# A change to a kernel

A Trainium2 kernel in Tile. Each change is traced through the code before it is run; then its result is given, and at the end why.

## The inputs

From the reference program:

~~~python
D_MODEL = 2048
BATCH = 1
SEQ = 256
DEPTH = 1
ATT_HEADS = 8
ATT_KV_HEADS = 2
HEAD_DIM = 128
IDX_HEADS = 8
IDX_DIM = 64
TOPK_MAX = 256
Q_BLOCK = 128
ROPE_THETA = 10000.0
ATT_SCALE = HEAD_DIM ** -0.5
IDX_SCALE = (IDX_HEADS * IDX_DIM) ** -0.5
HG_HEADS = 8
HG_KEY_DIM = 128
HG_VAL_DIM = 128
HG_CHUNK = 64
N_GROUPS = 4
EXPERTS_PER_GROUP = 8
N_EXPERTS = N_GROUPS * EXPERTS_PER_GROUP
EXPERT_FF = D_MODEL // 4
EPS = 1e-6
IN_SPLITS = (ATT_HEADS * HEAD_DIM, ATT_KV_HEADS * HEAD_DIM, ATT_KV_HEADS * HEAD_DIM,
             IDX_HEADS * IDX_DIM, IDX_DIM, IDX_HEADS,
             HG_HEADS * HG_KEY_DIM, HG_HEADS * HG_KEY_DIM, HG_HEADS * HG_VAL_DIM, HG_HEADS * HG_VAL_DIM,
             D_MODEL, D_MODEL)
IN_WIDTH = sum(IN_SPLITS)
kernel_name = 'hybrid_dsa_hgrn2_hmoe_block'
_first_inputs = setup_inputs
_narrow_inputs = setup_inputs
~~~

The reference program's inputs, by name, type and shape:

~~~text
x: float32 [1, 256, 2048]
c: float32 [1, 2048]
positions: int32 [1, 256]
w_ada: float32 [1, 2048, 12288]
b_ada: float32 [1, 12288]
g_norm1: float32 [1, 2048]
w_in: float32 [1, 2048, 10312]
g_head: float32 [1, 8, 128]
hg_lower_bounds: float32 [2, 1024]
w_attn_up: float32 [1, 1024, 2048]
w_hgrn_up: float32 [1, 1024, 2048]
w_out: float32 [1, 2048, 2048]
g_norm2: float32 [1, 2048]
w_router_group: float32 [1, 2048, 4]
b_router_group: float32 [1, 4]
w_router_expert: float32 [1, 2048, 32]
b_router_expert: float32 [1, 32]
w_exp_gate: float32 [1, 32, 2048, 512]
w_exp_up: float32 [1, 32, 2048, 512]
w_exp_down: float32 [1, 32, 512, 2048]
g_final: float32 [2048]
~~~

## The kernel

This version passes the check below. Parts that the changes do not touch are left out, as marked.

~~~python
from contextlib import ExitStack
import numpy as np
import concourse.bass as bass
from concourse import mybir
F32 = mybir.dt.float32
F32R = mybir.dt.float32r
I32 = mybir.dt.int32
AF = mybir.ActivationFunctionType
OP = mybir.AluOpType
AX = mybir.AxisListType
PSUM = bass.MemoryType.PSUM
D = 2048
S = 256
KT = D // 128
EPS = 1e-6
ATT_SCALE = 128 ** -0.5
IDX_SCALE = 512 ** -0.5
TOPK = 64
NEG = -1.0e30
LOWEST = -3.0e38
TAKEN = -3.3e38
C_HQ, C_HF, C_HI, C_HOG, C_GA, C_GH = 2120, 3144, 4168, 5192, 6216, 8264
N_EXP, CAP, FF = 32, 64, 512
FIRST_GROUPS = ((0, 1), (1, 3), (4, 5), (9, 7))
FIRST_STEPS, PRODUCT_STEPS = 2, 1
ADA_SKIP = 9
SH1, SC1, GT1, SH2, SC2, GT2 = range(6)
ADA_ORDER = [(part, j) for part in (SC2, SH2, GT1, GT2) for j in range(KT)]
OUT_CHUNKS = tuple((512 * i, 512) for i in range(4))
GATE2_ROWS = ((), (), (0, 1), (2, 3))
FIRST_COLS = [(0, 512), (512, 512), (1024, 512), (1536, 292), (1828, 292), (2120, 512), (2632, 512),
              (C_HF, 512), (C_HI, 512), (C_HF + 512, 512), (C_HI + 512, 512)]
GATHERS = (2, 2) + (4,) * 7
DOWN_CHUNKS = OUT_CHUNKS
LAST_CHUNKS = DOWN_CHUNKS[:3] + ((1536, 256), (1792, 256))
R2, XG = 6, 18
RING, T2 = 5, 18
def _two_pi():
    parts, rest = [], 2 * np.pi
    for _ in range(2):
        m, e = np.frexp(rest)
        p = float(np.ldexp(np.floor(m * 4096), e - 12))
        parts.append(p)
        rest -= p
    return parts + [float(np.float32(rest))]
TWO_PI = _two_pi()
K_ID, K_IOTA, K_KEEP = 0, 128, 192
K_U, K_V, K_SU, K_NC, K_INV, K_CH, K_N = 192, 320, 448, 576, 704, 800, 802
def constants():
    k = np.zeros((128, K_N), np.float32)
    i = np.arange(128)
    same = (i[:, None] // 64) == (i[None, :] // 64)
    k[:, K_ID:K_ID + 128] = np.eye(128)
    k[:, K_U:K_U + 128] = same & (i[:, None] <= i[None, :])
    k[:, K_V:K_V + 128] = same & (i[:, None] > i[None, :])
    k[:, K_SU:K_SU + 128] = i[:, None] < i[None, :]
    k[:, K_NC:K_NC + 128] = i[None, :] > i[:, None]
    for c0, dim in ((K_INV, 128), (K_INV + 64, 64)):
        k[:, c0:c0 + dim // 2] = np.power(np.float32(10000.0), -np.arange(0, dim, 2, dtype=np.float32) / np.float32(dim))
    k[:, K_IOTA:K_IOTA + 64] = np.arange(64)
    k[:, K_CH] = i < 64
    k[:, K_CH + 1] = i >= 64
    return k
def pieces(j0, nk):
    n = -(-nk // 4)
    for i in range(n):
        a, b = nk * i // n, nk * (i + 1) // n
        yield j0 + a, b - a
def _blocks():
    for j0, nk in FIRST_GROUPS:
        for c0, n in FIRST_COLS:
            for j, m in pieces(j0, nk):
                yield "w_in", j, m, c0, n
    taken = {c0 for c0, _ in FIRST_COLS}
    for c0 in range(C_HF, C_GH + D, 512):
        if c0 not in taken:
            for q in range(4):
                yield "w_in", 4 * q, 4, c0, 512
    for name, nk in (("w_attn_up", 8), ("w_hgrn_up", 8), ("w_out", 16)):
        for c0, n in OUT_CHUNKS:
            for q in range(nk // 4):
                yield name, 4 * q, 4, c0, n
PLACES = {}
_end = {}
for _a, _j, _m, _c, _n in _blocks():
    PLACES[_a, _j, _c, _n] = _a, _end.get(_a, 0), [128, _m, _n]
    _end[_a] = _end.get(_a, 0) + 128 * _m * _n
def packed(arrays):
    out = {n: np.empty(size, np.float32) for n, size in _end.items()}
    for (name, j, c, n), (_, off, shape) in PLACES.items():
        m = shape[1]
        w = arrays[name][0, 128 * j:128 * (j + m), c:c + n].reshape(m, 128, n)
        out[name][off:off + 128 * m * n] = w.transpose(1, 0, 2).reshape(-1)
    out["w_ada"] = np.ascontiguousarray(arrays["w_ada"][0].T)
    for name in ("w_exp_gate", "w_exp_up"):
        out[name] = np.ascontiguousarray(arrays[name][0].reshape(N_EXP, 4, 4, 128, FF).transpose(0, 1, 3, 2, 4))
    out["w_exp_down"] = np.ascontiguousarray(
        arrays["w_exp_down"][0].reshape(N_EXP, 4, 128, 4, 512).transpose(0, 3, 2, 1, 4))
    return out
class Block:
    def __init__(self, nc, tc, a):
        self.nc, self.tc, self.a = nc, tc, a
        with ExitStack() as ctx:
            self.ctx = ctx
            self.cst = ctx.enter_context(tc.tile_pool(name="cst", bufs=1))
            self.big = ctx.enter_context(tc.tile_pool(name="big", bufs=1))
            self.psum = ctx.enter_context(tc.tile_pool(name="ps", bufs=1, space=PSUM))
            self.n = 0
            self.sec = "a"
            with tc.tile_pool(name="dense", bufs=1, reuse_waits="tile") as self.dn:
                self.prepare()
                self.side = [self.attention(), self.hgrn()]
                self.first_columns()
                self.middle_columns()
                self.merge()
                self.project()
            with tc.tile_pool(name="moe", bufs=1, reuse_waits="tile") as self.moe:
                self.experts()
    def name(self, s):
        self.n += 1
        return f"{self.sec}_{s}{self.n}"
    def t8(self, shape, dt=F32):
        return self.big.tile(shape, dt, name=self.name("t8"), tag="t8", bufs=8)
    def t2(self, shape, dt=F32, tag="t2"):
        return self.dn.tile(shape, dt, name=self.name("t2"), tag=tag, bufs=T2)
    def t1(self, shape, dt=F32):
        return self.dn.tile(shape, dt, name=self.name("t1"), tag="t1", bufs=6)
    def sm(self, shape, dt=F32):
        n = int(np.prod(shape[1:]))
        return self.dn.tile(shape, dt, name=self.name("sm"), tag="sm" if n <= 32 else "smm", bufs=40 if n <= 32 else 8)
    def keep(self, shape, dt=F32):
        return self.cst.tile(shape, dt, name=self.name("c"))
    def keepd(self, shape, dt=F32):
        return self.dn.tile(shape, dt, name=self.name("d"))
    def step(self, n=1):
        sec = self.sec
        for _ in range(n):
            while self.side:
                try:
                    next(self.side[0])
                    break
                except StopIteration:
                    self.side.pop(0)
        self.sec = sec
    def acc(self):
        return self.psum.tile([128, 512], F32, name=self.name("acc"), tag="acc", bufs=4)
    def misc(self):
        return self.psum.tile([128, 512], F32, name=self.name("ps"), tag="misc", bufs=4)
    def unit(self, key):
        array, off, shape = PLACES[key]
        t = self.big.tile(shape, F32, name=self.name("u"), tag="ring", bufs=RING)
        n = int(np.prod(shape[1:]))
        self.nc.sync.dma_start(t.rearrange("p a b -> p (a b)"),
                               self.a[array][off:off + 128 * n].rearrange("(p n) -> p n", n=n))
        return t
    def rsqrt(self, v, n):
        nc = self.nc
        sh = self.sm([128, 32], I32)
        nc.vector.tensor_scalar(sh[:, :n], v.bitcast(I32), 1, None, op0=OP.logical_shift_right)
        yi = self.sm([128, 32], I32)
        nc.vector.tensor_scalar(yi[:, :n], sh[:, :n], -1.0, float(0x5F3759DF), op0=OP.mult, op1=OP.add)
        y = yi.bitcast(F32)[:, :n]
        t, u = self.sm([128, 32]), self.sm([128, 32])
        for third in (True, False):
            nc.vector.tensor_mul(t[:, :n], y, v)
            nc.vector.tensor_mul(t[:, :n], t[:, :n], y)
            if third:
                nc.vector.tensor_scalar(t[:, :n], t[:, :n], -1.0, 1.0, op0=OP.mult, op1=OP.add)
                nc.vector.tensor_scalar(u[:, :n], t[:, :n], 0.375, 0.5, op0=OP.mult, op1=OP.add)
                nc.vector.tensor_mul(t[:, :n], t[:, :n], u[:, :n])
                nc.vector.scalar_tensor_tensor(y, t[:, :n], 1.0, y, op0=OP.add, op1=OP.mult)
            else:
                nc.vector.tensor_scalar(t[:, :n], t[:, :n], -0.5, 1.5, op0=OP.mult, op1=OP.add)
                nc.vector.tensor_mul(y, y, t[:, :n])
        return y
    def mean_eps(self, ss, n):
        v = self.sm([128, 32])
        self.nc.vector.tensor_scalar(v[:, :ss.shape[-1]], ss, 1.0 / n, EPS, op0=OP.mult, op1=OP.add)
        return v[:, :ss.shape[-1]]
    def split_psum(self, ps, hi, lo, scale=1.0):
        nc = self.nc
        nc.scalar.activation(hi, ps, AF.Copy, scale=scale)
        if scale == 1.0:
            nc.vector.tensor_sub(lo, ps, hi.bitcast(F32))
        else:
            nc.vector.scalar_tensor_tensor(lo, ps, scale, hi.bitcast(F32), op0=OP.mult, op1=OP.subtract)
    def split_w(self, raw, n):
        nc = self.nc
        m = raw.shape[1]
        hi = self.dn.tile([128, m, n], F32R, name=self.name("wr"), tag="wr", bufs=3)
        lo = self.dn.tile([128, m, n], F32R, name=self.name("wl"), tag="wl", bufs=3)
        nc.scalar.activation(hi, raw, AF.Copy)
        nc.vector.tensor_sub(lo, raw, hi.bitcast(F32))
        return hi, lo
    def product(self, src, nk, c0, n, left, ps):
        nc = self.nc
        m = 1024 // n
        for u in range(nk // (2 * m)):
            raw = self.unit((src, 2 * m * u, c0, n))
            for q in range(2):
                hi, lo = self.split_w(raw[:, m * q:m * q + m, :], n)
                for jj in range(m):
                    j = m * (2 * u + q) + jj
                    for t in range(2):
                        lr, ll = left(j, t)
                        self.three(ps[t][:, :n], lr, ll, hi[:, jj, :], lo[:, jj, :], j == 0, j == nk - 1)
            self.next_ada()
            self.step(PRODUCT_STEPS)
    def three(self, out, lr, ll, hi, lo, start, stop):
        mm = self.nc.tensor.matmul
        mm(out, lr, hi, start=start, stop=False)
        mm(out, lr, lo, start=False, stop=False)
        mm(out, ll, hi, start=False, stop=stop)
    def prepare(self):
        self.sec = "pre"
        nc, a = self.nc, self.a
        q = nc.gpsimd
        k = self.keep([128, K_KEEP])
        kd = self.keepd([128, K_N - K_KEEP])
        self.ca = self.keepd([128, D])
        nc.sync.dma_start(self.ca, a["c"].to_broadcast([128, D]))
        nc.sync.dma_start(k, a["consts"][:, 0:K_KEEP])
        self.xt = []
        for t in range(2):
            x = self.t8([128, D])
            nc.sync.dma_start(x, a["x"][0, t * 128:(t + 1) * 128, :])
            self.xt.append(x)
        rows = self.dn.tile([128, 128], F32, name="rows")
        nc.scalar.dma_start(rows[0:96], a["b_ada"].rearrange("o (r f) -> (o r) f", f=128))
        nc.scalar.dma_start(rows[96:112], a["g_norm1"].rearrange("o (r f) -> (o r) f", f=128))
        nc.scalar.dma_start(rows[112:128], a["g_norm2"].rearrange("o (r f) -> (o r) f", f=128))
        q.dma_start(kd, a["consts"][:, K_KEEP:])
        grow = self.dn.tile([16, 128], F32, name="grow")
        q.dma_start(grow, a["g_final"].rearrange("(r f) -> r f", f=128))
        self.k, self.grow = k, grow
        self.ident = k[:, K_ID:K_ID + 128]
        self.U, self.V, self.SU, self.NC = [kd[:, i - K_KEEP:i - K_KEEP + 128] for i in (K_U, K_V, K_SU, K_NC)]
        self.inv = kd[:, K_INV - K_KEEP:K_INV - K_KEEP + 96]
        self.half = kd[:, K_CH - K_KEEP:K_CH - K_KEEP + 2]
        posi = self.keepd([128, 2], I32)
        q.dma_start(posi, a["positions"].rearrange("o (t p) -> (o p) t", p=128))
        self.posi = posi
        ones = self.keep([128, 128])
        nc.vector.memset(ones, 1.0)
        self.ones = ones
        nc.scalar.activation(self.ca, self.ca, AF.Silu)
        self.mod = [self.keep([128, 16]) if part in (SH2, SC2) else self.keepd([128, 16]) for part in range(6)]
        self.ada_i, self.ada_call = 0, 0
        cols = self.keep([128, 128])
        ps = self.misc()
        nc.tensor.transpose(ps[:, :128], rows, self.ident)
        nc.vector.tensor_copy(cols, ps[:, :128])
        self.cols = cols
        self.bsc = self.keepd([128, 32])
        nc.vector.tensor_scalar(self.bsc[:, :16], cols[:, 16:32], 1.0, None, op0=OP.add)
        nc.vector.tensor_scalar(self.bsc[:, 16:], cols[:, 64:80], 1.0, None, op0=OP.add)
    def first_norm(self):
        nc = self.nc
        self.yT = [self.t8([128, 8, 256]) for _ in range(2)]
        s1 = self.sm([128, 2])
        ss = self.sm([128, 4])
        scr = self.misc()
        for c in range(4):
            nc.scalar.activation(scr, self.xt[0][:, c * 512:(c + 1) * 512], AF.Square, accum_out=ss[:, c:c + 1])
        nc.vector.tensor_tensor_reduce(self.yT[1].rearrange("p a b -> p (a b)"), self.xt[1], self.xt[1], 1.0, 0.0, OP.mult,
                                       OP.add, s1[:, 1:2])
        nc.vector.tensor_reduce(s1[:, 0:1], ss, axis=AX.X, op=OP.add)
        r = self.rsqrt(self.mean_eps(s1, D), 2)
        dg = []
        for t in range(2):
            dg.append(self.t1([128, 128]))
            nc.scalar.activation(dg[t], self.ident, AF.Copy, scale=r[:, t:t + 1])
        for g in range(4):
            for t in range(2):
                ps = self.misc()
                for i in range(4):
                    j = 4 * g + i
                    nc.tensor.matmul(ps[:, i * 128:(i + 1) * 128], self.xt[t][:, j * 128:(j + 1) * 128], dg[t],
                                     start=True, stop=True)
                nc.scalar.activation(self.yT[g // 2][:, (g % 2) * 4:(g % 2) * 4 + 4, t * 128:(t + 1) * 128],
                                     ps.rearrange("p (i q) -> p i q", i=4), AF.Copy)
    def lower_bounds(self):
        self.sec = "lb"
        nc, a = self.nc, self.a
        lb = []
        for r in range(2):
            x = self.keepd([8, 128])
            nc.sync.dma_start(x, a["hg_lower_bounds"][r:r + 1, :].rearrange("o (h d) -> (o h) d", d=128))
            lb.append(x)
        mx = self.t1([8, 128])
        nc.vector.tensor_max(mx, lb[0], lb[1])
        for x in lb:
            nc.vector.tensor_sub(x, x, mx)
            nc.scalar.activation(x, x, AF.Exp)
        nc.vector.tensor_add(mx, lb[0], lb[1])
        nc.vector.reciprocal(mx, mx)
        nc.vector.tensor_mul(mx, mx, lb[0])
        nc.vector.tensor_scalar(lb[0], mx, 0.5, 0.5, op0=OP.mult, op1=OP.add)
        nc.vector.tensor_scalar(lb[1], mx, -0.5, 0.5, op0=OP.mult, op1=OP.add)
        ps = self.misc()
        for i in range(2):
            nc.tensor.transpose(ps[:, 8 * i:8 * i + 8], lb[i], self.ident[:8, :8])
        self.lbc = self.keepd([128, 16])
        nc.vector.tensor_copy(self.lbc, ps[:, 0:16])
        ps = self.misc()
        nc.tensor.transpose(ps[:, :16], self.grow, self.ident[:16, :16])
        self.gfin = self.keep([128, 16])
        nc.vector.tensor_copy(self.gfin, ps[:, :16])
    def ada(self, part, j):
        w = self.big.tile([128, D], F32, name=self.name("u"), tag="ring", bufs=RING)
        r = 128 * (KT * part + j)
        self.nc.sync.dma_start(w, self.a["w_ada"][r:r + 128, :])
        return lambda: self.nc.vector.tensor_tensor_reduce(w, w, self.ca, 1.0, 0.0, OP.mult, OP.add, self.mod[part][:, j:j + 1])
    def next_ada(self):
        self.ada_call += 1
        if self.ada_i < len(ADA_ORDER) and self.ada_call % ADA_SKIP:
            self.ada(*ADA_ORDER[self.ada_i])()
            self.ada_i += 1
    def gate_rows(self, part, b, out):
        nc = self.nc
        f = slice(4 * b, 4 * b + 4)
        col = self.sm([128, 4])
        nc.vector.tensor_add(col, self.mod[part][:, f], self.cols[:, KT * part:KT * part + KT][:, f])
        dg = self.t2([128, 512])
        for i in range(4):
            nc.scalar.activation(dg[:, i * 128:(i + 1) * 128], self.ident, AF.Copy, scale=col[:, i:i + 1])
        ps = self.misc()
        nc.tensor.matmul(ps, self.ones, dg, start=True, stop=True)
        nc.scalar.activation(out, ps, AF.Copy)
    def first_columns(self):
        self.sec = "first"
        nc, a = self.nc, self.a
        cols = FIRST_COLS
        z = [[None] * len(cols) for _ in range(2)]
        self.og = [[None] * 2 for _ in range(2)]
        self.f = [[None] * 2 for _ in range(2)]
        self.v = [[None] * 2 for _ in range(2)]
        groups = FIRST_GROUPS
        last = len(groups) - 1
        todo = [[(part, j) for j in range(j0, j0 + nk) for part in (SC1, SH1)] for j0, nk in groups]
        def features(g):
            j0, nk = groups[g]
            f = slice(j0, j0 + nk)
            G = self.sm([128, nk, 2])
            nc.vector.tensor_add(G[:, :, 0], self.mod[SC1][:, f], self.bsc[:, f])
            nc.vector.tensor_mul(G[:, :, 0], G[:, :, 0], self.cols[:, 96 + j0:96 + j0 + nk])
            nc.vector.tensor_add(G[:, :, 1], self.mod[SH1][:, f], self.cols[:, f])
            rest = []
            for i in range(nk):
                j = j0 + i
                h = self.t1([128, 256])
                hr, hl = self.hr[j // 8][:, j % 8, :], self.hl[j // 8][:, j % 8, :]
                nc.scalar.activation(h, self.yT[j // 8][:, j % 8, :], AF.Identity, scale=G[:, i, 0:1], bias=G[:, i, 1:2])
                nc.scalar.activation(hr, h, AF.Copy)
                rest.append((hl, h, hr))
            for hl, h, hr in rest:
                nc.vector.tensor_sub(hl, h, hr.bitcast(F32))
        def column(g, c):
            (j0, nk), (c0, n) = groups[g], cols[c]
            acc = [self.acc(), self.acc()]
            for u0, m in pieces(j0, nk):
                raw = self.unit(("w_in", u0, c0, n))
                for q in range(0, m, 2):
                    hi, lo = self.split_w(raw[:, q:min(q + 2, m), :], n)
                    for jj in range(min(2, m - q)):
                        j = u0 + q + jj
                        for t in range(2):
                            lr, ll = self.left_h(j, t)
                            self.three(acc[t][:, :n], lr, ll, hi[:, jj, :], lo[:, jj, :], j == j0, j == j0 + nk - 1)
            return acc
        def add(g, c, acc):
            c0, n = cols[c]
            for t in range(2):
                if g == 0:
                    if c >= 7:
                        z[t][c] = zh[t][:, c - 7, :]
                    elif n == 512:
                        z[t][c] = self.t2([128, 512])
                    else:
                        z[t][c] = self.zi[t][:, c0 - 1536:c0 - 1536 + n]
                    nc.scalar.activation(z[t][c], acc[t][:, :n], AF.Copy)
                else:
                    nc.vector.tensor_add(z[t][c], z[t][c], acc[t][:, :n])
        with self.tc.manual_schedule():
            blocks = [self.ada(*block) for block in todo[0]]
            self.first_norm()
            self.hr = [self.t8([128, 8, 256], F32R) for _ in range(2)]
            self.hl = [self.t8([128, 8, 256], F32R) for _ in range(2)]
            self.zi = [self.dn.tile([128, 584], F32, name=self.name("zi"), tag="zi", bufs=2) for _ in range(2)]
            zh = [self.t8([128, 4, 512]) for _ in range(2)]
            for sums in blocks:
                sums()
            features(0)
            before, blocks = None, []
            for g in range(last):
                ahead, k = todo[g + 1], len(cols) - 2
                for c in range(len(cols)):
                    acc = column(g, c)
                    fetched = [self.ada(*block) for block in ahead[len(ahead) * c // k:len(ahead) * (c + 1) // k]]
                    for sums in blocks:
                        sums()
                    blocks = fetched
                    if before:
                        add(*before)
                    if c == len(cols) - 1:
                        features(g + 1)
                    before = g, c, acc
            add(*before)
        self.zq = [z[t][0:2] for t in range(2)]
        self.zkv = [z[t][2] for t in range(2)]
        self.ziq = [self.zi[t][:, 0:512] for t in range(2)]
        self.zik = [self.zi[t][:, 512:584] for t in range(2)]
        self.sq = [z[t][5:7] for t in range(2)]
        for c in range(len(cols)):
            add(last, c, column(last, c))
            if 5 <= c <= 6:
                for t in range(2):
                    self.gate2(z[t][c], z[t][c], self.t2([128, 512]))
            if c > 4:
                self.step(FIRST_STEPS)
            if c == 0:
                self.lower_bounds()
                self.router_weights()
            if c in (7, 9):
                self.forget(c // 9, [z[t][c] for t in range(2)])
            if c in (8, 10):
                for t in range(2):
                    self.v[t][c // 10] = z[t][c]
    def forget(self, hh, z):
        nc = self.nc
        AB = []
        for i in range(2):
            ps = self.misc()
            self.spread(self.lbc[:, 8 * i + 4 * hh:8 * i + 4 * hh + 4], ps)
            x = self.t2([128, 512])
            nc.scalar.activation(x, ps, AF.Copy)
            AB.append(x)
        A, B = AB
        for t in range(2):
            f = z[t]
            nc.scalar.activation(f, f, AF.Tanh, scale=0.5)
            nc.vector.tensor_mul(f, f, B)
            nc.vector.tensor_add(f, f, A)
            self.f[t][hh] = f
    def left_h(self, j, t):
        s = slice(t * 128, (t + 1) * 128)
        return self.hr[j // 8][:, j % 8, s], self.hl[j // 8][:, j % 8, s]
    def rope_tables(self):
        self.sec = "rt"
        nc = self.nc
        self.cos, self.sin = [], []
        for t in range(2):
            pf = self.sm([128, 1])
            nc.vector.tensor_copy(pf, self.posi[:, t:t + 1])
            ang = self.t1([128, 96])
            nc.vector.tensor_scalar(ang, self.inv, pf, None, op0=OP.mult)
            ni = self.t1([128, 96], I32)
            nf = self.t1([128, 96])
            nc.vector.tensor_scalar(nf, ang, float(1.0 / (2 * np.pi)), None, op0=OP.mult)
            nc.vector.tensor_copy(ni, nf)
            nc.vector.tensor_copy(nf, ni)
            for part in TWO_PI:
                nc.vector.scalar_tensor_tensor(ang, nf, -part, ang, op0=OP.mult, op1=OP.add)
            nc.vector.tensor_scalar(ang, ang, float(np.float32(np.pi)), -float(np.float32(np.pi)), op0=OP.min, op1=OP.max)
            sin = self.keepd([128, 96])
            cos = self.keepd([128, 96])
            nc.scalar.activation(sin, ang, AF.Sin)
            nc.vector.scalar_tensor_tensor(nf, ang, -1.0, ang, op0=OP.mult, op1=OP.max)
            nc.vector.tensor_scalar(nf, nf, -1.0, float(np.pi / 2), op0=OP.mult, op1=OP.add)
            nc.scalar.activation(cos, nf, AF.Sin)
            self.cos.append(cos)
            self.sin.append(sin)
    def rope(self, z, heads, half, t, c0):
        nc = self.nc
        n = heads * 2 * half
        v = z.rearrange("p (h two d) -> p h two d", two=2, d=half)
        tc_ = self.t2([128, n])
        ts_ = self.t2([128, n])
        vc = tc_.rearrange("p (h two d) -> p h two d", two=2, d=half)
        vs = ts_.rearrange("p (h two d) -> p h two d", two=2, d=half)
        cos = self.cos[t][:, c0:c0 + half]
        sin = self.sin[t][:, c0:c0 + half]
        b = [128, heads, 2, half]
        nc.vector.tensor_mul(vc, v, cos[:, None, None, :].to_broadcast(b))
        nc.vector.tensor_mul(vs, v, sin[:, None, None, :].to_broadcast(b))
        nc.vector.tensor_sub(v[:, :, 0, :], vc[:, :, 0, :], vs[:, :, 1, :])
        nc.vector.tensor_add(v[:, :, 1, :], vc[:, :, 1, :], vs[:, :, 0, :])
    def attention(self):
        self.sec = "att"
        nc = self.nc
        self.rope_tables()
        self.sec = "att"
        ncf = self.NC
        late = self.keepd([128, 128], I32)
        nc.vector.tensor_copy(late, ncf)
        low = self.keepd([128, 128])
        nc.vector.memset(low, LOWEST)
        neg = self.keepd([128, 128])
        nc.vector.memset(neg, NEG)
        yield
        self.sec = "att"
        ikT = self.keepd([128, 256])
        iqT = []
        for t in range(2):
            ik2 = self.t1([128, 128])
            self.rope(self.zik[t][:, 0:64], 1, 32, t, 64)
            nc.vector.tensor_copy(ik2[:, 0:64], self.zik[t][:, 0:64])
            nc.vector.tensor_copy(ik2[:, 64:128], self.zik[t][:, 0:64])
            ps = self.misc()
            nc.tensor.transpose(ps[:, :128], ik2, self.ident)
            nc.scalar.activation(ikT[:, t * 128:(t + 1) * 128], ps[:, :128], AF.Copy)
        for t in range(2):
            self.rope(self.ziq[t], 8, 32, t, 64)
            ps = self.misc()
            for i in range(4):
                nc.tensor.transpose(ps[:, i * 128:(i + 1) * 128], self.ziq[t][:, i * 128:(i + 1) * 128], self.ident)
            q = self.t2([128, 512])
            nc.scalar.activation(q, ps, AF.Copy)
            iqT.append(q)
            yield
            self.sec = "att"
        bias = []
        for t in range(2):
            nk = 128 * (t + 1)
            w = self.sm([128, 8])
            nc.vector.tensor_scalar(w, self.zik[t][:, 64:72], float(np.float32(IDX_SCALE)), None, op0=OP.mult)
            sc = self.t1([128, 256])
            for h in range(8):
                p0 = 64 * (h % 2)
                ps = self.misc()
                nc.tensor.matmul(ps[:, :nk], iqT[t][p0:p0 + 64, (h // 2) * 128:(h // 2 + 1) * 128],
                                 ikT[p0:p0 + 64, :nk], start=True, stop=True)
                r = self.t1([128, 256])
                nc.scalar.activation(r[:, :nk], ps[:, :nk], AF.Relu)
                if h == 0:
                    nc.vector.tensor_scalar(sc[:, :nk], r[:, :nk], w[:, 0:1], None, op0=OP.mult)
                else:
                    nc.vector.scalar_tensor_tensor(sc[:, :nk], r[:, :nk], w[:, h:h + 1], sc[:, :nk], op0=OP.mult, op1=OP.add)
            yield
            self.sec = "att"
            diag = slice(t * 128, (t + 1) * 128)
            nc.vector.copy_predicated(sc[:, diag], late, low)
            for r in range(TOPK // 8):
                m8 = self.sm([128, 8])
                nc.vector.max(m8, sc[:, :nk])
                nc.vector.match_replace(sc[:, :nk], m8, sc[:, :nk], TAKEN)
            b = self.keepd([128, nk])
            nc.vector.tensor_scalar(b, sc[:, :nk], (LOWEST + TAKEN) / 2, NEG, op0=OP.is_gt, op1=OP.mult)
            nc.vector.copy_predicated(b[:, diag], late, neg)
            bias.append(b)
            yield
            self.sec = "att"
        kT = self.t2([128, 2, 256])
        for t in range(2):
            self.rope(self.zkv[t][:, 0:256], 2, 64, t, 0)
            ps = self.misc()
            for g in range(2):
                nc.tensor.transpose(ps[:, g * 128:(g + 1) * 128], self.zkv[t][:, g * 128:(g + 1) * 128], self.ident)
            nc.scalar.activation(kT[:, :, t * 128:(t + 1) * 128], ps[:, :256].rearrange("p (g s) -> p g s", g=2), AF.Copy)
            yield
            self.sec = "att"
        self.yaT = [self.t8([128, 8, 256], F32R) for _ in range(2)]
        for t in range(2):
            nk = 128 * (t + 1)
            for g in range(2):
                z = self.zq[t][g]
                self.rope(z, 4, 64, t, 0)
                ps = self.misc()
                for i in range(4):
                    nc.tensor.transpose(ps[:, i * 128:(i + 1) * 128], z[:, i * 128:(i + 1) * 128], self.ident)
                qT = self.t2([128, 512])
                nc.scalar.activation(qT, ps, AF.Copy)
                P = []
                for i2 in range(2):
                    yield
                    self.sec = "att"
                    ps = self.misc()
                    v = ps.rearrange("p (h s) -> p h s", h=2)[:, :, :nk]
                    for i in range(2):
                        nc.tensor.matmul(v[:, i, :], qT[:, (2 * i2 + i) * 128:(2 * i2 + i + 1) * 128], kT[:, g, :nk],
                                         start=True, stop=True)
                    L = self.t2([128, 2, 256])
                    for i in range(2):
                        nc.vector.scalar_tensor_tensor(L[:, i, :nk], v[:, i, :], float(np.float32(ATT_SCALE)), bias[t],
                                                       op0=OP.mult, op1=OP.add)
                    mx = self.sm([128, 2])
                    nc.vector.tensor_reduce(mx, L[:, :, :nk], axis=AX.X, op=OP.max, negate=True)
                    sm = self.sm([128, 2])
                    for i in range(2):
                        nc.scalar.activation(L[:, i, :nk], L[:, i, :nk], AF.Exp, bias=mx[:, i:i + 1], accum_out=sm[:, i:i + 1])
                    nc.vector.reciprocal(sm, sm)
                    for i in range(2):
                        nc.scalar.activation(L[:, i, :nk], L[:, i, :nk], AF.Copy, scale=sm[:, i:i + 1])
                    P.append(L)
                yield
                self.sec = "att"
                out = self.misc()
                for b in range(t + 1):
                    ps = self.misc()
                    for i in range(4):
                        nc.tensor.transpose(ps[:, i * 128:(i + 1) * 128], P[i // 2][:, i % 2, b * 128:(b + 1) * 128], self.ident)
                    pT = self.t2([128, 512])
                    nc.scalar.activation(pT, ps, AF.Copy)
                    nc.tensor.matmul(out, self.zkv[b][:, 256 + g * 128:256 + (g + 1) * 128], pT, start=b == 0, stop=b == t)
                s = slice(t * 128, (t + 1) * 128)
# ... lines 606 to 609 left out
    def dense_columns(self, c0):
        ps = [self.acc(), self.acc()]
        self.product("w_in", KT, c0, 512, self.left_h, ps)
        return ps
    def gate2(self, dst, ps, tmp):
        self.nc.scalar.activation(tmp, ps, AF.Tanh, scale=0.5)
        self.nc.vector.scalar_tensor_tensor(dst, tmp, 1.0, ps, op0=OP.add, op1=OP.mult)
    def middle_columns(self):
        self.sec = "hcol"
        nc, a = self.nc, self.a
        self.hog_columns()
        self.gates()
        while self.side:
            self.step()
# ... lines 624 to 637 left out
    def heads(self, x):
        return x.rearrange("p (h d) -> p h d", d=128)
    def hgrn(self):
# ... lines 641 to 652 left out
        for hh in range(2):
            for t in range(2):
# ... lines 655 to 677 left out
                T = []
# ... lines 679 to 729 left out
        for t, hh, on, r in late:
# ... lines 731 to 742 left out
    def spread(self, col, ps):
        nc = self.nc
        dg = self.t2([128, 512])
        for i in range(4):
            nc.vector.tensor_scalar(dg[:, i * 128:(i + 1) * 128], self.ident, col[:, i:i + 1], None, op0=OP.mult)
        nc.tensor.matmul(ps, self.ones, dg, start=True, stop=True)
    def gates(self):
        self.sec = "gate"
        self.sig = [[None] * 8 for _ in range(2)]
        for c in range(8):
            ps = self.dense_columns(C_GA + 512 * c)
            for t in range(2):
                g = self.t2([128, 512])
                self.nc.scalar.activation(g, ps[t], AF.Tanh, scale=0.5)
                self.sig[t][c] = g
    def left_of(self, pair):
        def left(j, t):
            s = slice(t * 128, (t + 1) * 128)
            return pair[0][:, j, s], pair[1][:, j, s]
        return left
    def left_m(self, j, t):
        s = slice(t * 128, (t + 1) * 128)
        return self.mT[j // 8][0][:, j % 8, s], self.mT[j // 8][1][:, j % 8, s]
# ... lines 766 to 786 left out
    def router_weights(self):
        nc, a = self.nc, self.a
        q = nc.sync
        wr = self.keepd([128, KT, 36])
        q.dma_start(wr[:, :, 0:4], a["w_router_group"][0].rearrange("(j p) e -> p j e", p=128))
        q.dma_start(wr[:, :, 4:36], a["w_router_expert"][0].rearrange("(j p) e -> p j e", p=128))
        br = self.keepd([128, 36])
        q.dma_start(br[:, 0:4], a["b_router_group"].to_broadcast([128, 4]))
        q.dma_start(br[:, 4:36], a["b_router_expert"].to_broadcast([128, 32]))
        self.wr, self.br = wr, br
        self.rev = self.keepd([128, 8])
        nc.vector.tensor_scalar(self.rev, self.k[:, K_IOTA:K_IOTA + 8], -1.0, 8.0, op0=OP.mult, op1=OP.add)
    def router_bias(self):
        nc = self.nc
        sh2, G2 = self.mod[SH2], self.mod[SC2]
        nc.vector.tensor_add(sh2, sh2, self.cols[:, KT * SH2:KT * SH2 + KT])
        nc.vector.tensor_add(G2, G2, self.bsc[:, KT:2 * KT])
        nc.vector.tensor_mul(G2, G2, self.cols[:, 112:128])
        tr = self.sm([128, 36])
        nc.vector.tensor_scalar(tr, self.wr[:, 0, :], sh2[:, 0:1], None, op0=OP.mult)
        for j in range(1, KT):
            nc.vector.scalar_tensor_tensor(tr, self.wr[:, j, :], sh2[:, j:j + 1], tr, op0=OP.mult, op1=OP.add)
        ps = self.misc()
# ... lines 810 to 812 left out
    def project(self):
# ... lines 814 to 818 left out
        chunks = OUT_CHUNKS
        ss = [self.sm([128, len(chunks)]) for _ in range(2)]
        rt = self.misc()
        for c, (c0, n) in enumerate(chunks):
# ... lines 823 to 839 left out
            for t in range(2):
# ... lines 841 to 848 left out
                for i in range(n // 128):
                    nc.tensor.matmul(rt[:, 64 * t:64 * t + 36], xT[:, i * 128:(i + 1) * 128], self.wr[:, c0 // 128 + i, :],
                                     start=c == 0 and i == 0 and t == 0, stop=c == len(chunks) - 1 and i == n // 128 - 1,
                                     skip_group_check=True)
        rstd = self.keep([128, 2])
# ... lines 854 to 858 left out
        self.rstd = rstd
        assert self.ada_i == len(ADA_ORDER)
        self.xs = [[self.t8([128, D], F32R) for _ in range(2)] for _ in range(2)]
        for c in range(4):
# ... lines 863 to 866 left out
    def route(self, rt):
        self.sec = "route"
        nc = self.nc
        V = nc.vector
        T = lambda n, m: self.sm([128, n, m])
# ... lines 872 to 876 left out
        def first(v, r, n):
            mx, eq, m = T(r, 1), T(r, n), T(r, 1)
            V.tensor_reduce(mx, v, axis=AX.X, op=OP.max)
            V.tensor_tensor(eq, v, mx.to_broadcast([128, r, n]), op=OP.is_equal)
            V.tensor_mul(eq, eq, self.rev[:, None, 0:n].to_broadcast([128, r, n]))
            V.tensor_reduce(m, eq, axis=AX.X, op=OP.max)
            V.tensor_tensor(eq, eq, m.to_broadcast([128, r, n]), op=OP.is_equal)
            return mx, eq
# ... lines 885 to 926 left out
        ps = self.misc()
# ... lines 928 to 935 left out
    def room(self, shape):
        tag, pool = self.ring_order[self.ring_i % len(self.ring_order)]
        self.ring_i += 1
        bufs = {"ring": RING, "t8": 8, "ring2": R2}[tag]
        return pool.tile(shape, F32, name=self.name("u"), tag=tag, bufs=bufs)
    def slot(self, src, shape):
        t = self.room(shape)
        if shape[2] == 512:
            self.nc.sync.dma_start(t.rearrange("p j f -> p (j f)"), src.rearrange("p j f -> p (j f)"))
        else:
            self.nc.sync.dma_start(t, src)
        return t
    def mt(self, shape, tag, bufs, dt=F32):
        return self.moe.tile(shape, dt, name=self.name(tag), tag=tag, bufs=bufs)
    def experts(self):
        self.sec = "moe"
        nc, a = self.nc, self.a
        self.ring_i = 0
        self.ring_order = [("ring", self.big)] * RING + [("t8", self.big)] * 1 + [("ring2", self.moe)] * R2
        self.z = self.x2
        self.we = wg, wu, wd = a["w_exp_gate"], a["w_exp_up"], a["w_exp_down"]
# ... lines 957 to 961 left out
        def places(g):
            P[g] = self.places(sum(GATHERS[:g]), GATHERS[g])
            xg[g] = []
        def block(e, u):
            g, i = group[e]
            if u == 0:
                gu[e] = self.acc()
            w = [self.slot(w[e, u], [128, 4, FF]) for w in (wg, wu)]
            if g == 0:
                self.gather(P[g], xg[g], 4 * u + 4)
            for jj in range(4):
                j = 4 * u + jj
                for k in range(2):
                    nc.tensor.matmul(gu[e][64 * k:64 * k + 64, :], xg[g][j][:, CAP * i:CAP * i + CAP], w[k][:, jj, :],
                                     start=j == 0, stop=j == KT - 1, skip_group_check=True)
        last = N_EXP - 2
        waiting = None
        with self.tc.manual_schedule():
            places(0)
            for e0 in range(0, N_EXP, 2):
                e1 = e0 + 1
                g, i = group[e1]
                more = i == GATHERS[g] - 1 and g + 1 < len(GATHERS)
                for u in range(1 if e0 else 0, 4):
                    block(e0, u)
                    if u == 1 and waiting:
                        self.scatter(*waiting)
# ... lines 989 to 992 left out
                for u in range(4):
                    block(e1, u)
                    if u == 0:
                        hT[e0] = self.hidden(gs)
# ... lines 997 to 1006 left out
                else:
                    block(e0 + 2, 0)
                h = hT.pop(e0), hT.pop(e1)
                for c0, n in LAST_CHUNKS if e0 == last else DOWN_CHUNKS:
# ... lines 1011 to 1017 left out
    def places(self, first, n):
        iota = self.k[:, K_IOTA:K_IOTA + CAP]
        P = []
        for t in range(2):
            p = self.mt([128, n, CAP], "P", 4, F32R)
            for i in range(n):
                e = first + i
                self.nc.vector.tensor_scalar(p[:, i, :], iota, self.pos[:, t, e:e + 1], None, op0=OP.is_equal)
            P.append(p.rearrange("p e s -> p (e s)"))
        return P
    def products_out(self, gu):
        gs = self.mt([128, FF], "gu", 2)
        self.nc.vector.tensor_copy(gs, gu)
        return gs
    def hidden(self, gs):
        nc = self.nc
        ps = self.misc()
        for f in range(4):
            nc.tensor.transpose(ps[:, f * 128:(f + 1) * 128], gs[:, f * 128:(f + 1) * 128], self.ident)
        v = ps.rearrange("p (f s) -> p f s", f=4)
        si = self.mt([128, 4, CAP], "si", 2)
        nc.scalar.activation(si, v[:, :, 0:CAP], AF.Silu)
        h = self.mt([128, 4, CAP], "hT", 4)
        nc.vector.tensor_mul(h, si, v[:, :, CAP:2 * CAP])
        return h
    def weighted_places(self, e0):
        iota = self.k[:, K_IOTA:K_IOTA + CAP]
        Pc = []
        for t in range(2):
            p = self.mt([128, 2, CAP], "Pc", 4)
            for i in range(2):
                self.nc.vector.tensor_scalar(p[:, i, :], iota, self.pos[:, t, e0 + i:e0 + i + 1],
                                             self.comb[:, t, e0 + i:e0 + i + 1], op0=OP.is_equal, op1=OP.mult)
            Pc.append(p)
        return Pc
    def turned_places(self, Pc):
        nc = self.nc
        ps = self.misc()
        for t in range(2):
            nc.tensor.transpose(ps[:, t * 128:(t + 1) * 128], Pc[t].rearrange("p e s -> p (e s)"), self.ident)
        sc = self.mt([128, 256], "S", 2, F32R)
        nc.vector.tensor_scalar(sc, ps[:, 0:256], 0.0, None, op0=OP.is_gt)
        scr = self.mt([128, 256], "Sw", 2)
        cw = self.mt([128, 1], "cw", 2)
        nc.scalar.activation(scr, ps[:, 0:256], AF.Copy, accum_out=cw)
        return sc, cw
# ... lines 1064 to 1078 left out
    def overflow(self, wg, wu, wd, gt2):
        nc, tc = self.nc, self.tc
        V = nc.vector
        mm = nc.tensor.matmul
        n = nc.values_load(self.flag[0:1, 0:1], min_val=0, max_val=2 * S)
        with tc.If(n > 0):
            P = []
# ... lines 1086 to 1091 left out
            room = [self.room([128, 8, 256]) for _ in range(2)]
            self.ring_i, self.ring_order = 0, [("ring2", self.moe)] * R2
            xg = self.gather(P, [], KT, [room[j // 8][:, j % 8, :] for j in range(KT)])
            with tc.For_i(0, N_EXP, 1) as e:
# ... lines 1096 to 1129 left out
    def gather(self, P, xg, upto, room=None):
        nc = self.nc
        n = P[0].shape[-1]
        while len(xg) < upto:
            j = len(xg)
            ps = self.misc()
            for t in range(2):
                for i in range(2):
                    nc.tensor.matmul(ps[:, 0:n], self.xs[t][i][:, j * 128:(j + 1) * 128], P[t], start=t == 0 and i == 0,
                                     stop=t == 1 and i == 1)
            x = room[j] if room else self.mt([128, n], "xg", XG)
            nc.scalar.activation(x, ps[:, 0:n], AF.Identity, scale=self.mod[SC2][:, j:j + 1], bias=self.mod[SH2][:, j:j + 1])
            xg.append(x)
        return xg
    def scatter(self, sc, ys, c0, n, e0):
        s = slice(c0, c0 + n)
        for t in range(2):
            ps = self.misc()
            for i in range(2):
                self.nc.tensor.matmul(ps[:, :n], sc[:, t * 128:(t + 1) * 128], ys[i], start=i == 0, stop=i == 1)
            self.nc.vector.tensor_add(self.z[t][:, s], self.z[t][:, s], ps[:, :n])
        if e0 == N_EXP - 2:
            self.scale_columns(c0, n)
    def rows_of(self, col):
        dg = self.mt([128, 512], "ys", 2)
        for i in range(4):
            self.nc.vector.tensor_scalar(dg[:, i * 128:(i + 1) * 128], self.ident, col[:, i:i + 1], None, op0=OP.mult)
        ps = self.acc()
        self.nc.tensor.matmul(ps, self.ones, dg, start=True, stop=True)
        return ps
    def prepare_finish(self):
        nc = self.nc
        self.zg = [self.big.tile([128, D], F32, name=self.name("zg"), tag="ring", bufs=RING) for _ in range(2)]
        self.ring_i, self.ring_order = 0, [("ring", self.big)] * 2 + [("ring2", self.moe)] * R2
        self.ss = [self.mt([128, len(LAST_CHUNKS)], "ss", 2) for _ in range(2)]
        self.gf = []
        for c in range(4):
            ps = self.rows_of(self.gfin[:, 4 * c:4 * c + 4])
            for i in range(2):
                x = self.mt([128, 256], "xg", XG)
                nc.scalar.activation(x, ps[:, 256 * i:256 * i + 256], AF.Copy)
                self.gf.append(x)
    def scale_columns(self, c0, n):
        nc = self.nc
        c = [c for c, _ in LAST_CHUNKS].index(c0)
        for t in range(2):
            scr = self.mt([128, n], "ys", 2)
            nc.scalar.activation(scr, self.z[t][:, c0:c0 + n], AF.Square, accum_out=self.ss[t][:, c:c + 1])
        for t in range(2):
            for b in range(c0, c0 + n, 256):
                nc.vector.tensor_mul(self.zg[t][:, b:b + 256], self.z[t][:, b:b + 256], self.gf[b // 256])
    def finish(self):
        self.sec = "fin"
        nc, a = self.nc, self.a
        V = nc.vector
# ... lines 1185 to 1187 left out
        self.sm = lambda shape, dt=F32: self.moe.tile(shape, dt, name=self.name("sm"), tag="sm", bufs=8)
# ... lines 1189 to 1195 left out
def body(nc, tc, a):
    Block(nc, tc, a)
_INS = ["x", "c", "positions", "w_ada", "b_ada", "g_norm1", "w_in", "g_head", "hg_lower_bounds", "w_attn_up", "w_hgrn_up",
        "w_out", "g_norm2", "w_router_group", "b_router_group", "w_router_expert", "b_router_expert",
        "w_exp_gate", "w_exp_up", "w_exp_down", "g_final"]
def kernel(**inputs):
# ... lines 1202 to 1208 left out
    a = {n: nc.dram_tensor(n, v.shape, mybir.dt.from_np(v.dtype), kind="ExternalInput").ap() for n, v in arrays.items()}
    a["out"] = nc.dram_tensor("out", (1, S, D), F32, kind="ExternalOutput").ap()
# ... lines 1211 to 1215 left out
~~~

## The check

Each version is built for the chip and then run in the instruction-level simulator with its race detector on. The run must end, and the outputs must be finite and agree with the reference within bounds. A version can fail by a data race, a semaphore race, a deadlock, NaN or inf, wrong values, a read of memory that it has not written, or a refusal by the build. The simulator fills memory that was never written with NaN and refuses most reads of bytes that still belong to an earlier tile. Tile gives a tile its slot at its first write; tiles of one tag take their slots in the order in which the code first writes them, while other ready work may be reordered; a deadlock over slots is found when the kernel is built.

## Change 1, to the kernel above

~~~diff
--- before.py
+++ after.py
@@ -21,7 +21,7 @@
 TAKEN = -3.3e38
 C_HQ, C_HF, C_HI, C_HOG, C_GA, C_GH = 2120, 3144, 4168, 5192, 6216, 8264
 N_EXP, CAP, FF = 32, 64, 512
-FIRST_GROUPS = ((0, 1), (1, 3), (4, 5), (9, 7))
+FIRST_GROUPS = ((0, 2), (2, 3), (5, 4), (9, 4), (13, 3))
 FIRST_STEPS, PRODUCT_STEPS = 2, 1
 ADA_SKIP = 9
 SH1, SC1, GT1, SH2, SC2, GT2 = range(6)
@@ -33,8 +33,8 @@
 GATHERS = (2, 2) + (4,) * 7
 DOWN_CHUNKS = OUT_CHUNKS
 LAST_CHUNKS = DOWN_CHUNKS[:3] + ((1536, 256), (1792, 256))
-R2, XG = 6, 18
-RING, T2 = 5, 18
+R2, XG = 5, 18
+RING, T2 = 6, 14
 def _two_pi():
     parts, rest = [], 2 * np.pi
     for _ in range(2):
@@ -254,7 +254,7 @@
         self.bsc = self.keepd([128, 32])
         nc.vector.tensor_scalar(self.bsc[:, :16], cols[:, 16:32], 1.0, None, op0=OP.add)
         nc.vector.tensor_scalar(self.bsc[:, 16:], cols[:, 64:80], 1.0, None, op0=OP.add)
-    def first_norm(self):
+    def first_norm(self, early):
         nc = self.nc
         self.yT = [self.t8([128, 8, 256]) for _ in range(2)]
         s1 = self.sm([128, 2])
@@ -271,6 +271,8 @@
             dg.append(self.t1([128, 128]))
             nc.scalar.activation(dg[t], self.ident, AF.Copy, scale=r[:, t:t + 1])
         for g in range(4):
+            if g == 1:
+                early()
             for t in range(2):
                 ps = self.misc()
                 for i in range(4):
@@ -383,25 +385,24 @@
                     nc.vector.tensor_add(z[t][c], z[t][c], acc[t][:, :n])
         with self.tc.manual_schedule():
             blocks = [self.ada(*block) for block in todo[0]]
-            self.first_norm()
+            def early():
+                for sums in blocks:
+                    sums()
+                features(0)
             self.hr = [self.t8([128, 8, 256], F32R) for _ in range(2)]
             self.hl = [self.t8([128, 8, 256], F32R) for _ in range(2)]
             self.zi = [self.dn.tile([128, 584], F32, name=self.name("zi"), tag="zi", bufs=2) for _ in range(2)]
             zh = [self.t8([128, 4, 512]) for _ in range(2)]
-            for sums in blocks:
-                sums()
-            features(0)
-            before, blocks = None, []
+            self.first_norm(early)
+            before = None
             for g in range(last):
-                ahead, k = todo[g + 1], len(cols) - 2
+                ahead, k = todo[g + 1], len(cols) - 1
                 for c in range(len(cols)):
                     acc = column(g, c)
-                    fetched = [self.ada(*block) for block in ahead[len(ahead) * c // k:len(ahead) * (c + 1) // k]]
-                    for sums in blocks:
-                        sums()
-                    blocks = fetched
                     if before:
                         add(*before)
+                    for block in ahead[len(ahead) * c // k:len(ahead) * (c + 1) // k]:
+                        self.ada(*block)()
                     if c == len(cols) - 1:
                         features(g + 1)
                     before = g, c, acc
~~~

### Trace

**Step 1. Diff, hunk by hunk.**
- `FIRST_GROUPS`: four groups become five, `((0,2),(2,3),(5,4),(9,4),(13,3))`. This touches the `w_in` packing keys, the ring shapes and the group loop.
- `R2` 6→5, `RING` 5→6, `T2` 18→14: slots of tags `ring2`, `ring`, `t2`.
- `first_norm(early)`: a callback runs at `g == 1`, between evacuations into `yT`.
- `first_columns`: `hr`, `hl`, `zi`, `zh` are created before `first_norm`; the sums of group 0 and `features(0)` move into `early`.
- Group loop: `k = len(cols) - 1`; each `ada` block is fetched and summed in the same trip, after `add(*before)`.

**Step 2. Groups and packing.** The sizes 2+3+4+4+3 give 16, contiguous from 0, so every j is covered once. `pieces` gives n = 1 for each group: (0,2), (2,3), (5,4), (9,4), (13,3). `_blocks()` and `column` both call `pieces(j0, nk)`, so the `PLACES` keys match the `unit` keys. For m = 3, q takes 0 and 2, with 2 and 1 planes split. For m = 4, both splits have two planes. The largest unit is [128,4,512], 8192 bytes, as before. `start` is at `j == j0` and `stop` at `j == j0 + nk - 1`, so each accumulation group is opened and closed. Here the first matmul of each group clears the written-bits that the Trainium skill's PSUM page describes, and `start` marks that matmul. Each `acc` tile has its own bank.

**Step 3. Space.** `ring` gains 8192 bytes. `t2` loses 4 × 2048 = 8192 bytes in `dense`, and `ring2` loses 8192 bytes in `moe`. Net growth is zero in both phases. `G` has at most 8 elements and stays in `sm`.

**Step 4. Does `early` read bytes not yet written?** `features(0)` covers j = 0, 1. It reads `yT[0][:, 0:2, :]`, all 256 columns. The g = 0 trip writes `yT[0][:, 0:4, t*128:(t+1)*128]` for t = 0 and 1, and `early()` comes only at g = 1. `mod[SC1]` and `mod[SH1]` columns 0 and 1 come from four `sums` in `blocks`, called first inside `early`. `bsc` and `cols` are written in `prepare`. `self.hr` and `self.hl` are bound before the call. The reads are covered.

**Step 5. Slots in `early`.** Four `ada` tiles fit six ring slots. `t1` holds `dg[0]`, `dg[1]` and two `h`, four of six. Later groups need at most four `h`.

For `t8`, first writes come in the order xt0, xt1, yT1, yT0, hr0, hl0, then zh0 and zh1 at g = 0, c = 7. That fills eight. `hr[1]` and `hl[1]` are first written when j reaches 8, in `features(2)`, issued in the g = 1 trips. By then the `xt` readers of `first_norm` are past, so two slots are free. Creating `zh` earlier gives it no slot, because the slot comes at the first write.

**Step 6. Could the manual order cycle?** In `early`, ScalarE waits for VectorE sums, which wait for DMAs of four ring tiles and for `ca`. None of these waits for evacuations g = 1..3. In the group loop the order is unit DMA, splits, matmuls, `add` of the previous pair, `ada` DMA, its sum. Each `ada` tile is released by its own reduce, and each unit by its splits. `acc` has four banks against two pairs in flight. Every wait points back in program order.

**Step 7. Are all `ada` columns ready?** With k = 10 and six blocks, c = 9 takes `[5:6]` and c = 10 takes `[6:6]`. With eight, c = 9 takes `[7:8]` and c = 10 is empty. `features(g+1)` runs at c = 10 after those sums. The last group is reached through g = 3. Dropping the deferred list loses nothing, because `self.ada(*block)()` sums at once.

**Step 8. `t2` with 14 slots in `first_columns`.** Columns 0, 1, 2, 5, 6 hold 10 tiles. `gate2` adds one temporary. Attention's second `ziq` rope adds `iqT[0]` and two temporaries: 13. The second key rope holds `kT` plus two: 13. At c = 9, step 10 has consumed `zq[0][0]`, so 9 + `kT` + `qT` = 11. Then `forget(1)` holds A, a diagonal and B: at most 14. This fits, with nothing to spare.

**Step 9. Does `gates` overrun `t2`?** `g = self.t2([128, 512])` followed by `self.sig[t][c] = g` makes 8 × 2 = 16 tiles, two more than the slots. Nothing printed reads them inside `gates`. The two tiles of c = 7 therefore need two releases first.

Which work can release them? The presumable readers are in `merge`, whose lines are left out. `gates` is not in a manual schedule, so other ready work may run ahead of the blocked tanh. The blocked column holds two of the four `acc` banks, which leaves two for a later column pair. Its ring and `wr`/`wl` tiles are already read and are not held.

If `merge` consumes gates for chunk 0 in place, sig slots free and c = 7 follows. If hidden lines need a new `t2` tile first, or `hgrn` still needs `t2` after the last gate, the build finds a cycle.

**Step 10. How much side work remains at the last gates?** Six columns give 12 steps. Each `product` over 16 planes makes four units, so eight gate columns give 32 steps; `hog_columns` is left out. Attention has 1+2+4+2+16 = 25 yields. About 19 or more steps are thus left for `hgrn` before the gates end, so its tiles may well precede the last sig tiles. Its own `t2` demand is left out, so the concurrent peak cannot be formed.

**Step 11. Experts.** `ring_order` has 6 + 1 + 5 = 12 entries, as before. After `prepare_finish`, two ring slots hold `zg` and the rotation has 2 + 5 entries. The overflow rotation has five; its loop is partly left out.

**Step 12. Weighing.** Nothing printed shows a missing write, an illegal operand or a wrong value. The riskiest new access is the read of `yT[0]` in `early`, closed by the `g == 1` condition. The one real exposure is a build-time slot deadlock from 16 gate tiles in 14 slots, which reordering can relieve and which printed lines do not prove. The forecast is a narrow pass, with deadlock the main alternative.

Verdict before the run: it passes the check (chance of passing: 56 in 100).

### Result

The version deadlocked.

~~~text
DeadlockException: Deadlock detected!
Tile hog_t2691_2980 (needed by I-2981, InstActivation from kernel.py::616) is waiting for a slot of tag 't2' of pool 'dense' (bufs=14); all of that tag's slots are held by att_t2563_2406, att_t2677_2914, att_t2687_2965, first_t2104_408, first_t2105_410, first_t271_285, first_t277_307, first_t278_309, first_t296_381, first_t297_383, hog_t2646_2763, hog_t2647_2767, hog_t2648_2771, hog_t2690_2976.
Tile gate_acc737_3196 (needed by I-3206, InstMatmult from kernel.py::211) is waiting for a slot of tag 'acc' of pool 'ps' (bufs=4); all of that tag's slots are held by gate_acc692_2984, gate_acc693_2985, gate_acc736_3195, hog_acc650_2775.
Tile gate_wr752_3271 (needed by I-3273, InstActivation from kernel.py::192) is waiting for a slot of tag 'wr' of pool 'dense' (bufs=3); all of that tag's slots are held by gate_wr739_3199, gate_wr741_3215, gate_wr750_3255.
Tile gate_u826_3601 (needed by I-3602, InstDMACopy from kernel.py::314) is waiting for a slot of tag 'ring' of pool 'big' (bufs=6); all of that tag's slots are held by gate_u749_3253, gate_u768_3321, gate_u779_3378, gate_u794_3447, gate_u808_3510, gate_u821_3567.
If the tiles on a line above must be live at the same time, raise bufs= for their tag or give some of them another tag.
  line 1212, in kernel: with tile.TileContext(nc) as tc:
~~~

## Trying a fix

The message names `hog_t2691_2980` as waiting in `gate2`'s tanh: tag `t2` has 14 slots, held by 3 `att`, 7 `first` and 4 `hog` tiles. No gate tile holds one, so the peak comes before the sixteen sig tiles of step 9. The blocked tanh likely keeps `hog_acc650_2775`; three `gate_acc` tiles hold the other banks, so matmuls stall, then `wr` and `ring`. The line `RING, T2 = 6, 14` set it off by paying for one ring slot with four `t2` slots. A repair that keeps these tiles in `t2` and their order must supply the fifteenth slot and those for later tiles. Keeping six ring slots beside eighteen `t2` slots adds 8192 bytes, and the printed dense tiles leave less than that of 208 KiB. The exchange, `R2` included, is therefore returned; the five groups, `early` and the immediate sums stay.

~~~diff
--- before.py
+++ after.py
@@ -34,6 +34,6 @@
 DOWN_CHUNKS = OUT_CHUNKS
 LAST_CHUNKS = DOWN_CHUNKS[:3] + ((1536, 256), (1792, 256))
-R2, XG = 5, 18
-RING, T2 = 6, 14
+R2, XG = 6, 18
+RING, T2 = 5, 18
 def _two_pi():
     parts, rest = [], 2 * np.pi
~~~

Eighteen `t2` slots carried the same attention, hog and gate tiles in the passing kernel, and pool totals return to its values. Five ring slots still hold the four `ada` tiles of `early`, and later each `ada` tile is released by its own sum. The rotation stays at 12 entries. What remains is untested: a slot order that five groups could shift, and the changed summation order, which could move a near-tied selection. Both weigh little beside the proven counts. Chance of passing: 88 in 100.

The patched version passed the check.

The pass confirms that eighteen `t2` slots end the deadlock with the five groups and `early` kept; the patched version was not run on a chip. The patch cures the fault and gives up one part of the change, the exchange of slots. Neither counts between fourteen and eighteen nor the return of `R2` alone was tried. That the blocked tanh keeps `hog_acc650_2775` is inferred, since the lines of `hog_columns` are left out.

## Why change 1 failed

The rule that decides is in the check text: the first writes of one tag keep code order. Attention at t = 1 can release its two `L` tiles, `kT` and `zkv` only by going on, and its next `t2` tile, `pT = self.t2([128, 512])`, comes in code after the blocked hog tile, so reordering cannot help. The four `sq` tiles and three of the four hog tiles likely wait for `hgrn`, whose lines are left out and which `step` starts only once attention has ended. Before the change, the eighteen slots of `T2` let that hog tile and `pT` be written.

On a chip. The build stops while the instructions are being ordered, so no program exists and nothing reaches a chip.

The trace in hindsight. The trace suspected the right tag, but at the wrong place and with the wrong outcome. Step 8 ends its count inside `first_columns`: "This fits, with nothing to spare." No step counted `t2` during `hog_columns()`, although `middle_columns` calls it before `gates()`.

The printed code gave most of that count. `sq` (4), `zkv` (2), `kT`, the two `L` and an unused `zq` make 10. `C_HOG` to `C_GA` spans two 512-wide columns, and `self.og` has four places. The four hog tiles that the message lists make 14, which leaves no slot for any further `t2` tile; the lines that create them are left out.

Step 9 looked for releases by other ready work, and step 12 said that "reordering can relieve" the shortage. Neither applied the first-write order to attention's own later `t2` tiles.

The 16 `sig` tiles against 14 slots are a real count. But step 9 counted them as if they had the tag to themselves, so it placed the shortage at c = 7; the tag was full before the first gate column could write one. The patched version has 18 slots.

To carry over. When a change lowers `bufs` of a tag, count the live tiles, those of interleaved generators included, in every phase that allocates the tag, not only in the phase edited. When the tag is full, treat a holder as unable to release if its release needs a tile of the same tag that comes in code after the blocked one.
